# A change to a kernel

A Trainium2 kernel in raw Bass. Each change is traced through the code before it is run; then its result is given, and at the end why.

## The inputs

From the reference program:

~~~python
D_MODEL = 1024
BATCH = 1
SEQ = 128
DEPTH = 1
DEC_BATCH = 1
DEC_SEQ = 512
PAST_LEN = 128
GRID_W = 64
N_HEADS = 8
QK_DIM = 64
V_DIM = 2 * QK_DIM
QK_COLS = N_HEADS * 2 * QK_DIM
V_COLS = N_HEADS * V_DIM
AXIS_DIM = QK_DIM // 2
ROPE_BASE = 10000.0
CONV_W = D_MODEL
CONV_K = 3
N_GROUPS = 4
EXPERTS_PER_GROUP = 4
N_EXPERTS = N_GROUPS * EXPERTS_PER_GROUP
TOP_K = 2
D_EXPERT = 512
Q_BLOCK = 128
IN_COLS = 3 * CONV_W + 2 * QK_COLS + V_COLS + 2 * D_MODEL
EPS = 1e-6
kernel_name = "hybrid_diffusion_conv_diffattn_hmoe_step"
_drawn_inputs = setup_inputs
def setup_inputs(seed: int = 0) -> dict:
    key = jax.random.key(seed)
    ks = jax.random.split(key, 32)
    f32 = jnp.float32
    def nrm(k, shape, scale=1.0):
        return jax.random.normal(k, shape, f32) * scale
    d = D_MODEL
    return {
        "x_prompt": nrm(ks[0], (BATCH, SEQ, d)),
        "x_sample": nrm(ks[1], (DEC_BATCH, DEC_SEQ, d)),
        "cache_k": nrm(ks[2], (DEC_BATCH, DEPTH, PAST_LEN, N_HEADS, 2, QK_DIM)),
        "cache_v": nrm(ks[3], (DEC_BATCH, DEPTH, PAST_LEN, N_HEADS, V_DIM)),
        "c": nrm(ks[4], (DEC_BATCH, d)),
        "c_ctx": nrm(ks[5], (d,)),
        "w_ada": nrm(ks[6], (DEPTH, d, 6 * d), d ** -0.5),
        "b_ada": nrm(ks[7], (DEPTH, 6 * d), 0.02),
        "norm1_g": 1.0 + nrm(ks[8], (DEPTH, d), 0.02),
        "w_in": nrm(ks[9], (DEPTH, d, IN_COLS), d ** -0.5),
        "conv_w": nrm(ks[10], (DEPTH, CONV_K, CONV_W), CONV_K ** -0.5),
        "w_conv_out": nrm(ks[11], (DEPTH, CONV_W, d), CONV_W ** -0.5),
        "q_norm_g": 1.0 + nrm(ks[12], (DEPTH, QK_DIM), 0.02),
        "k_norm_g": 1.0 + nrm(ks[13], (DEPTH, QK_DIM), 0.02),
        "lambda_q1": nrm(ks[14], (DEPTH, QK_DIM), 0.1),
        "lambda_k1": nrm(ks[15], (DEPTH, QK_DIM), 0.1),
        "lambda_q2": nrm(ks[16], (DEPTH, QK_DIM), 0.1),
        "lambda_k2": nrm(ks[17], (DEPTH, QK_DIM), 0.1),
        "subln_g": 1.0 + nrm(ks[18], (DEPTH, V_DIM), 0.02),
        "w_attn_out": nrm(ks[19], (DEPTH, V_COLS, d), V_COLS ** -0.5),
        "w_o": nrm(ks[20], (DEPTH, d, d), d ** -0.5),
        "norm2_g": 1.0 + nrm(ks[21], (DEPTH, d), 0.02),
        "w_grp": nrm(ks[22], (DEPTH, d, N_GROUPS), d ** -0.5),
        "b_grp": nrm(ks[23], (DEPTH, N_GROUPS), 0.01),
        "w_exp": nrm(ks[24], (DEPTH, d, N_EXPERTS), d ** -0.5),
        "b_exp": nrm(ks[25], (DEPTH, N_EXPERTS), 0.01),
        "w1": nrm(ks[26], (DEPTH, N_EXPERTS, d, D_EXPERT), d ** -0.5),
        "w3": nrm(ks[27], (DEPTH, N_EXPERTS, d, D_EXPERT), d ** -0.5),
        "w2": nrm(ks[28], (DEPTH, N_EXPERTS, D_EXPERT, d), D_EXPERT ** -0.5),
    }
def setup_inputs(seed=0):
    import zlib
    import numpy as np
    out = dict(_drawn_inputs(seed))
    spreads = {}
    factors = {'q_norm_g': 6.288,
     'k_norm_g': 2.826,
     'lambda_q1': 8.0,
     'lambda_q2': 4.457,
     'lambda_k2': 3.253,
     'subln_g': 13.319,
     'b_grp': 15.51,
     'b_exp': 14.283,
     'cache_k': 8.0,
     'cache_v': 8.0,
     'norm2_g': 3.943}
    for name, (base, spread) in spreads.items():
        noise = np.random.default_rng([zlib.crc32(name.encode()), seed]).standard_normal(out[name].shape)
        drawn = base * np.exp(spread * noise) if base else spread * noise
        out[name] = __import__('jax').numpy.asarray(drawn.astype(out[name].dtype))
    for name, factor in factors.items():
        out[name] = (out[name] * factor).astype(out[name].dtype)
    return out
~~~

## The kernel

This version passes the check below. Parts that the changes do not touch are left out, as marked.

~~~python
import math
from contextlib import ExitStack
import numpy as np
import concourse.bass as bass
from concourse import mybir
P = 128
D = 1024
N_LAT = 512
N_CTX = 128
T = N_LAT + N_CTX
NT = T // P
CTX = NT - 1
KT = D // P
HEADS = 8
QK = 64
GROUP_HEADS = 4
GROUPS = HEADS // GROUP_HEADS
GW = GROUP_HEADS * P
# ... lines 19 to 32 left out
LANE = 64
# ... lines 34 to 37 left out
ADA_PAIRS = [(0, 2), (1, 3), (4, 5), (6, 7), (8, 9), (10, 11)]
# ... lines 39 to 43 left out
for _name, _n in (("b_ada", 48), ("g1", 8), ("g2", 8), ("conv", 24), ("subln", 1), ("cT", 16), ("tokid", NT)):
# ... lines 45 to 47 left out
for _name, _n in (("qg", 64), ("kg", 64), ("lam", 256), ("b_route", 20), ("desc", 4), ("ebase", 16)):
    ROW[_name] = (sum(n for _, n in ROW.values()), _n)
ROWS = sum(n for _, n in ROW.values())
TIME = (0, 3, 1, 4, 2)
PAIR_TILES = ((3, 1), (4, 2))
PAIR_OFFSET = (64, 192)
# ... lines 54 to 65 left out
FEATURES = [("cc", 0), ("cx", 0), ("cb", 0), ("cc", 1), ("cx", 1), ("cb", 1), ("gc", 0), ("gc", 1), ("cv", 0), ("cv", 1), ("ga", 0), ("ga", 1),
            ("at", 0), ("at", 1)]
FCHUNK = {name: j for j, name in enumerate(FEATURES)}
FJOBS = 2 * len(FEATURES)
PRODUCTS = ("p1", "p6", "p7", "p5", "p2", "p3", "p4")
BANKS = 6
HALF = T // 2
QUARTER = T // 4
# ... lines 74 to 88 stand in the diff
    if _fill[1] == "p1" or _fill[2] == 0:
        FC[_fill] = len(FC) + 1
    if _fill[1] != "p1":
        FEV[_fill] = len(FEV) + 1
def fill_done(q, name, part=None):
    return FILL[(q, name, part)] + 1
def chunk_done(j):
    return max(n for (q, _, _), n in FILL.items() if q // 2 == j) + 1
def fill_bank(q, name, part=None):
    return FILL[(q, name, part)] % BANKS
# ... lines 99 to 112 left out
    return sum(item(i) is not None and not is_wide(i) for i in range(n))
def psum_jobs():
    def xT(k):
        return ("xT", k, "dve" if k % 2 == 0 else "act")
    def T(z):
# ... lines 118 to 126 left out
    first = [("prod", (0, a, "p1"), "act") for a in range(2)]
# ... lines 128 to 160 left out
    last = NT - 1
    return jobs + [("x2T", 2 * last + 1, "act"), ("route", last, "dve"), ("rank", last, "dve")]
JOBS = psum_jobs()
INDEX = {(kind, n): j for j, (kind, n, _) in enumerate(JOBS)}
EMPTIED = [None] * len(JOBS)
_count = {"dve": 0, "act": 0}
for _j in [INDEX[name] for name in START_EMPTIED] + list(range(len(START_EMPTIED), len(JOBS))):
# ... lines 168 to 170 left out
def job_bank(j):
    if JOBS[j][:2] in START_BANK:
        return START_BANK[JOBS[j][:2]]
    if j < INDEX[("wo", 0)]:
        return (j - INDEX[("prod", (3 * (j >= INDEX[("qk", 2 * NT)]) + 2, 0, "p4"))] + 6) % 8
    return 2 * ((j - INDEX[("wo", 0)]) % 4)
# ... lines 177 to 183 left out
COUPLES = EXPERTS // 2
# ... lines 185 to 207 left out
        first, second = (("b", "a") if t + 1 == COUPLES else ("a", "b"))
# ... lines 209 to 225 left out
def build(nc, io):
    f32, i32, u32 = mybir.dt.float32, mybir.dt.int32, mybir.dt.uint32
    ALU, ACT, AX = mybir.AluOpType, mybir.ActivationFunctionType, mybir.AxisListType.X
    mult, add, sub = ALU.mult, ALU.add, ALU.subtract
    with ExitStack() as ctx:
        def sb(name, cols, dt=f32, rows=P):
            return ctx.enter_context(nc.sbuf_tensor(name, [rows, cols], dt))
        def sem(name):
            return ctx.enter_context(nc.semaphore(name))
# ... lines 235 to 249 left out
        ropeC = sb("ropeC", 2 * 4 * 64)
        ropeS = sb("ropeS", 2 * 4 * 64)
# ... lines 252 to 276 left out
        psum = ctx.enter_context(nc.psum_tensor("psum", [P, 4096], f32))
        def psum_at(off):
            return psum[:, off:off + 512]
        Z = 10240
        def at(off, n, rows_=P):
            return arena[0:rows_, off:off + n]
        hT = at(0, KT * T).rearrange("p (k t) -> p k t", k=KT)
# ... lines 284 to 292 left out
        qk_s = [at(Z + 14848 + 512 * b, 512) for b in range(2)]
# ... lines 294 to 302 left out
        oT = at(Z, KT * T).rearrange("p (k t) -> p k t", k=KT)
        uT = at(Z + 5120, KT * T).rearrange("p (k t) -> p k t", k=KT)
        mixT = at(5120, KT * T).rearrange("p (k t) -> p k t", k=KT)
        th = x_sb[:, :].rearrange("p (s k t) -> p s k t", s=4, k=4)
        tu = at(5120, KT * T).rearrange("p (s k t) -> p s k t", s=4, k=4)
        to = at(Z + 5120, KT * T).rearrange("p (s k t) -> p s k t", s=4, k=4)
        merged = at(Z + 10240, KT * T).rearrange("p (k t) -> p k t", k=KT)
        t_m = at(Z + 15360, 2 * T).rearrange("p (a t) -> p a t", a=2)
        u2, u3 = at(Z + 16640, HALF), at(Z + 16960, HALF)
        p1, c22 = ropeC[:, 0:HALF], ropeS[:, 0:HALF]
# ... lines 313 to 331 left out
        part16 = [at(Z + 17232 + 16 * n, EXPERTS) for n in range(10)]
        looked = at(Z, RULES * 2 * NT * EXPERTS).rearrange("p (v n e) -> p v n e", v=RULES, n=2 * NT)
# ... lines 334 to 340 stand in the diff
        wide_hot = [at(Z + 15776 + 4 * TABLE * b, 4 * TABLE).rearrange("p (j e) -> p j e", j=2) for b in range(2)]
        pair_hot = at(Z + 16512, NT * 2 * TILES).rearrange("p (i j e) -> p i j e", i=NT, j=2)
# ... lines 343 to 346 left out
        sg_half, hh_half = ropeS[:, 0:512], hots[:, 0:512]
# ... lines 348 to 353 left out
        raw_slot = [slot[j].rearrange("p (k n) -> p k n", k=KT) for j in range(2)]
        sum_slot = [slot[2 + j].rearrange("p (s k n) -> p s k n", s=4, k=4) for j in range(2)]
# ... lines 356 to 371 left out
        def chunk_src(name):
            kind, n = name
# ... lines 374 to 406 left out
        s_oss, s_osd, s_on = sem("o_squares"), sem("o_sqrt"), sem("o_normed")
        s_rowpack, s_rowsT, s_rowsout = sem("rowpack_ready"), sem("rowsT_copied"), sem("rows_stored")
        s_g1rows, s_m2rows, s_g2rows = sem("gate1_rows"), sem("mod2_rows"), sem("gate2_rows")
        s_fs, s_th, s_tu, s_to = sem("weight_sums_made"), sem("h_sums_made"), sem("u_sums_made"), sem("o_sums_made")
        s_fp, s_fc, s_fev, s_fuse = (sem(n) for n in (
            "feature_product_done", "first_product_copied", "feature_product_read", "first_copy_used"))
        s_used, s_sig, s_oTp, s_oT = sem("feature_job_used"), sem("gates_ready"), sem("o_transposed"), sem("oT_copied")
        s_rowsTp, s_rbias, s_rbias_read = sem("rows_transposed"), sem("router_bias_summed"), sem("router_bias_read")
        s_mixT, s_xback = sem("merged"), sem("x_reloaded")
# ... lines 416 to 438 left out
        block = ctx.enter_context(nc.Block())
# ... lines 440 to 442 left out
        def job_done(eng, kind, n):
            eng.wait_ge(s_job, INDEX[(kind, n)] + 1)
        def job_psum(kind, n):
            bank = 512 * job_bank(INDEX[(kind, n)])
            return psum[:, bank:bank + 512 * len(banks_of(INDEX[(kind, n)]))]
        def product_psum(q, name, part=None):
            bank = 512 * fill_bank(q, name, part)
            return psum[:, bank:bank + (HALF if part is None else 512)]
# ... lines 451 to 460 stand in the diff
            lo = (None, 64, 192, 384, 512)[i]
            return block_[:, :, lo:lo + P]
# ... lines 463 to 477 left out
        def _(sp):
# ... lines 479 to 482 left out
            def load_early(p):
                for half in range(2):
                    for c in range(2):
                        n = 2 * p + c
                        part = early_slot[n].rearrange("p (k n) -> p k n", k=KT)[:, 4 * half:4 * half + 4, :]
                        src = chunk_src(("ada", ADA_PAIRS[p][c]))[:, 4 * half:4 * half + 4, :]
                        sp.dma_start(part, src).then_inc(s_w[n] if half else s_early[p], 16)
            load_early(0)
            sp.dma_start(raw_slot[0][:, 0:4, :], first_q[:, 0:4, :]).then_inc(s_first, 16)
            load_early(1)
            sp.dma_start(raw_slot[0][:, 4:KT, :], first_q[:, 4:KT, :]).then_inc(s_raw[0], 16)
# ... lines 494 to 501 left out
            def load_round(g, r):
                m = 3 * g + r
                sp.dma_start(raw_slot[m % 2], chunk_src(("in", 6 + 2 * r + g))).then_inc(s_raw[m % 2], 16)
# ... lines 505 to 526 left out
            def load_feature(j):
                kind, c = FEATURES[j]
# ... lines 529 to 630 left out
            with sp.If(job > 0):
                sp.wait_ge(s_ofst, job)
                sp.sem_inc(s_ofst, 1)
# ... lines 634 to 636 left out
        def _(pool):
            steps = [0]
            def link(ins):
                steps[0] += 1
                ins.then_inc(s_pool, 1)
                pool.wait_ge(s_pool, steps[0])
# ... lines 643 to 647 left out
            nc.gpsimd.affine_select(out=tri[:, :], in_=tri[:, :], compare_op=ALU.is_ge, fill=1.0, base=0,
                                    pattern=[[-1, P]], channel_multiplier=1).then_inc(s_const, 1)
            nc.gpsimd.iota(ramp[:, :], pattern=[[1, P]], base=0, channel_multiplier=0).then_inc(s_ramp, 1)
            def weight_sum(w, made, step, signal, value):
                w11, w12, w21, w22 = w[:, 0:4, 0:256], w[:, 4:8, 0:256], w[:, 0:4, 256:512], w[:, 4:8, 256:512]
                out, a_, b_, op = ((made[:, 2], w11, w21, sub), (made[:, 0], w21, w22, add), (made[:, 1], made[:, 0], w11, sub),
                                   (made[:, 3], w12, made[:, 1], sub))[step]
                if step >= 2:
# ... lines 656 to 667 stand in the diff
                if (m, step) == (0, 0):
                    pool.wait_ge(s_first, 16)
                elif step == int(m == 0):
                    pool.wait_ge(s_raw[m % 2], 16 * (m // 2 + 1))
                weight_sum(raw_slot[m % 2], sum_slot[m % 2], step, s_ws, 4 * m)
            def rope(z):
# ... lines 674 to 696 left out
                src = qk_n[b].rearrange("p (s x a f) -> p s x a f", s=8, x=2, a=2)
# ... lines 698 to 702 left out
                nc.gpsimd.tensor_tensor(qk_r[b], qk_r[b], qk_s[b], add).then_inc(s_zr, 1)
# ... lines 704 to 706 left out
            for g in range(GROUPS):
                for r in (Q, K):
                    m = 3 * g + r + 1
                    for part in range(NT):
                        rope(round_start(g, r) + part)
                        if part < 4:
                            if part == 0 and m == 2:
                                job_done(pool, "prod", (0, 1, "p4"))
                            if part == 0 and m == 4:
                                pool.wait_ge(s_vprod, len(PRODUCTS))
# ... lines 717 to 723 left out
            for j in range(len(FEATURES)):
                if j == 0:
                    job_done(pool, "prod", (4, 1, "p4"))
                elif j == 1:
                    pool.wait_ge(s_vprod, len(PRODUCTS) * GROUPS)
                    pool.wait_ge(s_fp, fill_done(0, "p1"))
                else:
# ... lines 731 to 739 stand in the diff
            def take_rows(lat, ctx_, signal, value):
                nc.gpsimd.indirect_dma_start(acc, None, io["y_sample"], bass.IndirectOffsetOnAxis(ap=lat, axis=0),
                                             bounds_check=N_LAT - 1, oob_is_err=False).then_inc(signal, 16)
                pool.wait_ge(signal, value)
# ... lines 744 to 826 left out
        def _(act):
# ... lines 828 to 894 left out
            for g in range(GROUPS):
# ... lines 896 to 968 left out
                act.wait_ge(s_vprod, len(PRODUCTS) * g + 1)
                A(first_p, v_psum("p1"), ACT.Copy).then_inc(s_vp1, 1)
# ... lines 971 to 983 left out
            A(rowpackT[:, :], psum[0:48, 3072:3200], ACT.Copy).then_inc(s_rowsT, 1)
            act.wait_ge(s_nv, 16 * GROUPS)
            def oT_copies(q, steps):
                for step in steps:
                    j = oT_step(q, step)
                    if j is not None:
                        i, half = divmod(j, 2)
                        act.wait_ge(s_oTp, j + 1)
                        rows_ = psum_at(3072 + 512 * (j % 2)).rearrange("p (h t) -> p h t", h=4)
                        dst = tile_tokens(oT[:, 4 * half:4 * half + 4, :], i)
                        if i == 0:
                            rows_ = rows_.rearrange("p h (s t) -> p h s t", s=2)
                        A(dst, rows_, ACT.Copy, scale=rowpack[:, 0:1]).then_inc(s_oT, 1)
# ... lines 997 to 1013 stand in the diff
                    A(dst[:, n0, :], dst[:, n0, :], ACT.Sigmoid)
                    act.wait_ge(s_used, q + 1)
# ... lines 1016 to 1022 stand in the diff
                i, half = divmod(j, 2)
                act.wait_ge(s_x2, j + 1)
                A(h2[:, i, 512 * half:512 * (half + 1)], x_sb[:, D * i + 512 * half:D * i + 512 * (half + 1)], ACT.Square,
                  accum_out=stat[:, j:j + 1]).then_inc(s_x2ss, 1)
                evict("x2T", j, x2T[:, i, 4 * half:4 * half + 4, :], job_psum("x2T", j)[:, 0:512].rearrange("p (k t) -> p k t", k=4))
                if half:
                    act.wait_ge(s_x2sum, i + 1)
                    A(stat[:, 3 * NT + i:3 * NT + i + 1], stat[:, 2 * NT + i:2 * NT + i + 1], ACT.Sqrt, bias=eps[:, :],
# ... lines 1031 to 1033 left out
            A(h2[:, CTX, :], gate1[:, 0, :], ACT.Copy, scale=stat[:, 5 * NT - 1:5 * NT]).then_inc(s_last_scaled, 1)
            act.wait_ge(s_rexp_in, 1)
            A(g_exp, g_less, ACT.Exp)
            A(e_exp, e_less, ACT.Exp).then_inc(s_rexp, 1)
# ... lines 1038 to 1040 left out
            def tokens_T(n, half=False):
                act.wait_ge(s_T, n + 1)
                A((xgT_half if half else xgT).rearrange("p k s -> p (k s)"), psum[:, 0:1024], ACT.Copy).then_inc(s_xgT, 1)
            def silu_main(n):
# ... lines 1045 to 1047 left out
                A(sg, gate_psum, ACT.Silu).then_inc(s_sg, 1)
            def silu_half(t):
# ... lines 1050 to 1053 left out
                A(sg_half[up:up + LANE, :], half_psum[gate:gate + LANE, :], ACT.Silu).then_inc(s_sg_half, 1)
            def hidden_T(n):
# ... lines 1056 to 1058 left out
                A(hhT.rearrange("p k s -> p (k s)"), hiddenT_psum, ACT.Copy).then_inc(s_hhT, 1)
            def half_hidden_T(t):
# ... lines 1061 to 1063 left out
                made = half_psum[:, 0:256].rearrange("p (k s) -> p k s", k=4)
                A(hhT_half[:, :, half_base(t):half_base(t) + LANE], made, ACT.Copy).then_inc(s_hhT_half, 1)
            act.wait_ge(s_late, 1)
            A(late_rows, late_psum, ACT.Copy).then_inc(s_late_rows, 1)
# ... lines 1068 to 1070 left out
            A(late_rowsT, late_rows_psum[0:16, 0:P], ACT.Copy).then_inc(s_late_copied, 1)
# ... lines 1072 to 1092 left out
            def more(r, c, k):
# ... lines 1094 to 1096 left out
                A(sg, gate_psum, ACT.Silu).then_inc(s_sg, 1)
                act.wait_ge(s_HT, k + (COUPLES + 1))
                A(hhT.rearrange("p k s -> p (k s)"), hiddenT_psum, ACT.Copy).then_inc(s_hhT, 1)
            more_chunks(act, more)
        @block.vector
        def _(dve):
            V = nc.vector
            steps = [0]
            def link(ins):
                steps[0] += 1
                ins.then_inc(s_dve, 1)
                dve.wait_ge(s_dve, steps[0])
# ... lines 1109 to 1123 left out
            def ada_copy(p):
                job_done(dve, "adaT", p)
                made = job_psum("adaT", p)[:, 0:16].rearrange("p (t l v) -> p l t v", t=4, v=2)
# ... lines 1127 to 1138 left out
            def xT_copy(k):
                job_done(dve, "xT", k)
                for v, (lo, hi) in enumerate(((0, N_LAT), (N_LAT, T))):
                    last = V.tensor_scalar(hT[:, k, lo:hi], job_psum("xT", k)[:, lo:hi], a1[:, 2 * k + v:2 * k + v + 1],
                                           mod[:, 2 * k + v:2 * k + v + 1], mult, add)
                last.then_inc(s_emptied["dve"], 1)
            def token_sums(sums_, src, step, made):
                s11, s12, s21, s22 = (src[:, 4 * d:4 * d + 4, HALF * t:HALF * (t + 1)] for d in range(2) for t in range(2))
                if step:
# ... lines 1148 to 1159 stand in the diff
            dve.wait_ge(s_xn, NT)
            for k in (2, 3):
                emptied(dve, INDEX[("xT", k)])
            token_sums(th, hT, 0, s_th)
# ... lines 1164 to 1173 left out
            V.reduce_sum(neglam[:, 0:2], qk_s[0][:, 0:128].rearrange("p (a n) -> p a n", a=2), axis=AX).then_inc(s_lamx, 1)
# ... lines 1175 to 1191 left out
            def qk_norm(z):
# ... lines 1193 to 1198 left out
                V.reduce_sum(ss, qk_s[b].rearrange("p (s d) -> p s d", d=QK), axis=AX).then_inc(s_ss, 1)
# ... lines 1200 to 1203 left out
                made = job_psum("qk", z)[:, 0:512] if is_plain(z) else kept(i)
                ins = V.tensor_tensor(qk_n[b].rearrange("p (s d) -> p s d", d=QK), made.rearrange("p (s d) -> p s d", d=QK),
                                      rs.unsqueeze(2).to_broadcast([P, 8, QK]), mult)
                if is_plain(z):
                    ins.then_inc(s_emptied["dve"], 1)
# ... lines 1209 to 1233 left out
                read_product(m, a, "p2", kept(early_tile)[:, 0:256], first_p)
                read_product(m, a, "p3", kept(late_tile)[:, 0:256], second_u)
                if m not in (2, 5):
                    dve.sem_inc(s_kept, 1)
                read_product(m, a, "p4", kept(early_tile)[:, 256:512], third_u)
                if m not in (2, 5):
                    dve.sem_inc(s_kept, 1)
            def value_read(g, name, out, value, last=True):
                dve.wait_ge(s_vprod, len(PRODUCTS) * g + PRODUCTS.index(name) + 1)
                ins = V.tensor_tensor(out, v_psum(name), value, add)
# ... lines 1244 to 1246 left out
            for g in range(GROUPS):
# ... lines 1248 to 1282 left out
                def o_copy(n):
                    dve.wait_ge(s_pv, n + 1)
                    if item(n) is None:
                        ov = o_tok[:, CTX, GW * g:GW * (g + 1)].rearrange("p (h n) -> p h n", h=GROUP_HEADS)
                        made = psum[:, 3584:4096].rearrange("p (h n) -> p h n", h=GROUP_HEADS)
# ... lines 1288 to 1290 left out
                    made = 1536 * (n % 2) + 1024 if is_wide(n) else 3840
# ... lines 1292 to 1331 left out
                value_read(g, "p5", kept(late_tile)[:, 256:512], third_u, last=False)
                value_read(g, "p5", second_u, second_u)
                value_read(g, "p2", kept(early_tile)[:, 0:256], first_p)
                value_read(g, "p3", kept(late_tile)[:, 0:256], second_u)
                value_read(g, "p4", kept(early_tile)[:, 256:512], third_u)
                for m in range(3, ITEMS + 3):
# ... lines 1338 to 1340 left out
                    o_copy(n - 3)
                    if m <= ITEMS:
# ... lines 1343 to 1349 stand in the diff
                if i == NT - 1:
                    last.then_inc(s_oss, 1)
                    link(V.tensor_scalar(rowpack[:, 0:1], col("subln"), 1.0 - LAM_INIT, None, mult))
# ... lines 1353 to 1368 left out
            def router_parts(step):
                rw = rwts[:, :].rearrange("p (k n) -> p k n", k=KT)
                if step == 0:
                    dve.wait_ge(s_rwts, 16)
                    dve.wait_ge(s_fp, chunk_done(FCHUNK[("ga", 1)]))
# ... lines 1374 to 1377 left out
                dve.sem_inc(s_rpart, 1)
            def feature_job(q, between):
                kind, c = FEATURES[q // 2]
                n0 = 4 * c + q % 2
# ... lines 1382 to 1407 stand in the diff
                    out = t_m[:, a, lo:hi] if kind == "cx" else factor[:, n, lo:hi]
                    return V.tensor_tensor(out, value, factor[:, n, lo:hi], mult)
# ... lines 1410 to 1434 stand in the diff
                if kind == "at":
# ... lines 1436 to 1448 stand in the diff
            dve.wait_ge(s_nk, 16 * GROUPS)
            dve.wait_ge(s_nv, 16 * GROUPS)
# ... lines 1451 to 1458 stand in the diff
                    for i, when in enumerate((10, 11, 11, 12, 13)):
# ... lines 1460 to 1468 stand in the diff
                        token_sums(tu, uT, 2 * (q % 2) + step, s_tu)
                    if j == FCHUNK[("ga", 0)]:
                        if q % 2 == 0 and step == 0:
                            dve.wait_ge(s_oT, 2 * NT)
                        token_sums(to, oT, 2 * (q % 2) + step, s_to)
                    if q == 2 * FCHUNK[("at", 0)] and step == 0:
# ... lines 1475 to 1481 stand in the diff
            V.tensor_tensor(r_bias.rearrange("p (v n) -> p v n", v=2), psum[:, 3072:3112].rearrange("p (v n) -> p v n", v=2),
                            row("b_route").unsqueeze(1).to_broadcast([P, 2, 20]), add).then_inc(s_rbias_read, 1)
# ... lines 1484 to 1494 left out
                V.tensor_tensor(t_wo, job_psum("wo", j)[:, 0:512], gate1[:, int(i == CTX), 512 * n:512 * (n + 1)],
                                mult).then_inc(s_emptied["dve"], 1)
# ... lines 1497 to 1520 left out
            def choose(i):
                v = int(i == CTX)
                logit, best, first, out = rt[i][:, 100:120], rt[i][:, 120:121], rt[i][:, 121:122], rt[i][:, 122:126]
# ... lines 1524 to 1545 left out
                if i:
                    ins = V.tensor_tensor(tile_upto(i), tile_upto(i - 1), tile_both(i), add)
                else:
                    ins = V.tensor_copy(tile_upto(i), tile_both(i))
# ... lines 1550 to 1792 left out
        def _(pe):
# ... lines 1794 to 1859 left out
                def block(i, d):
                    return raw[:, 4 * d:4 * d + 4, 256 * i:256 * (i + 1)]
                def tokens(d, t):
                    return hT[:, 4 * d:4 * d + 4, HALF * t + off:HALF * t + off + P]
# ... lines 1864 to 2058 left out
            def feature_bank(q, name, part=None):
                g = FILL[(q, name, part)]
                if q == 0 and name in ("p7", "p3"):
                    pe.wait_ge(s_o, ITEMS * GROUPS - (name == "p7"))
                if g >= BANKS:
                    before = FILLS[g - BANKS]
                    if before in FEV:
                        pe.wait_ge(s_fev, FEV[before])
                    else:
                        pe.wait_ge(s_fc, FC[before])
                return product_psum(q, name, part)
            def feature_product(q, name, w, src):
                out = feature_bank(q, name)
# ... lines 2072 to 2091 stand in the diff
                kind, c = FEATURES[j]
                raw, made = raw_slot[j % 2], sum_slot[j % 2]
# ... lines 2094 to 2100 stand in the diff
                        pe.wait_ge(s_tu, 4)
                    if kind == "at":
                        pe.wait_ge(s_oT, 2 * NT)
                        pe.wait_ge(s_to, 4)
                def block(i, d):
                    return raw[:, 4 * d:4 * d + 4, 256 * i + P * a:256 * i + P * (a + 1)]
                def weight_sum(s):
                    return made[:, s, :, P * a:P * (a + 1)]
                def tokens(d, t):
                    return src[:, 4 * d:4 * d + 4, HALF * t:HALF * (t + 1)]
# ... lines 2111 to 2122 left out
                            last = tr(psum[:, 3072 + 512 * (n % 2) + P * h:3200 + 512 * (n % 2) + P * h], o_tok[:, i, lo:lo + P], ident[:, :])
                        last.then_inc(s_oTp, 1)
# ... lines 2125 to 2136 stand in the diff
                if q == 2 * FCHUNK[("at", 0)] + 1:
                    pe.wait_ge(s_rpart, 1)
                    mm(psum[:, 3072:3112], ones[:, :], r_part, start=True, stop=True).then_inc(s_rbias, 1)
            last_job = FJOBS - 1
            pe.wait_ge(s_fc, FC[(last_job, "p1", None)])
            def wo_part(j, ps, part, steps=range(4)):
                i, n = divmod(j, 2)
                w = o_slot[n]
                pe.wait_ge(s_w[O_SLOT[n]], 32)
                pe.wait_ge(s_mixT, 2 + 2 * part)
                for k in (4 * part + step for step in steps):
                    last = mm(ps[:, 0:512], mixT[:, k, P * i:P * (i + 1)], w[:, k, :], start=(k == 0), stop=(k == KT - 1))
# ... lines 2149 to 2173 left out
            def count(tiles):
                pe.wait_ge(s_upto, tiles)
                mm(count_psum[tiles - NT + 1], ones[:, :], rt[tiles - 1][:, 48:64], start=True, stop=True).then_inc(s_count, 1)
# ... lines 2177 to 2433 left out
~~~

## The check

Each version is built for the chip and then run in the instruction-level simulator with its race detector on. The run must end, and the outputs must be finite and agree with the reference within bounds. A version can fail by a data race, a semaphore race, a deadlock, NaN or inf, wrong values, a read of memory that it has not written, or a refusal by the build. The simulator fills memory that was never written with NaN and refuses most reads of bytes that still belong to an earlier tile.

## Change 1, to the kernel above

~~~diff
--- before.py
+++ after.py
@@ -74,15 +74,23 @@
 ROUND_LOADS = 16 * 3 * GROUPS // 2
 O_SLOT, LATE_SLOT = (2, 0), (1, 3)
 EARLIER = (32, 32, 0, 0, 32, 32)
-DEEP = "p4"
 PARTS = (("p1", "p6"), ("p7", "p5"), ("p2", "p3", "p4"))
+WIDER = range(1, 6)
+def deep_names(j):
+    return ("p7", "p5", "p4") if j in WIDER else ("p4",)
 FILLS = []
-for _q in range(FJOBS):
-    for _name in PRODUCTS:
-        if _name != DEEP:
-            FILLS.append((_q, _name, None))
-        elif _q % 2 == 0:
-            FILLS += [(_q, _name, _part) for _part in range(len(PARTS))]
+SUMS_DONE = {}
+_sums = 0
+for _j in range(len(FEATURES)):
+    SUMS_DONE[(_j, "first")] = _sums = _sums + 4
+    for _name in deep_names(_j):
+        SUMS_DONE[(_j, _name)] = _sums = _sums + 4
+    for _q in (2 * _j, 2 * _j + 1):
+        for _name in PRODUCTS:
+            if _name not in deep_names(_j):
+                FILLS.append((_q, _name, None))
+            elif _q % 2 == 0:
+                FILLS += [(_q, _name, _part) for _part in range(len(PARTS))]
 FILL = {fill: n for n, fill in enumerate(FILLS)}
 FC, FEV = {}, {}
 for _fill in FILLS:
@@ -334,7 +342,11 @@
         ten = [at(Z + 1024 + 10 * n, 2 * NT) for n in range(5)]
         hots = sb("slot_one_hots", 2 * SLOTS + T)
         first_p, second_u, third_u = at(9728, 256), at(9984, 256), hots[:, 512:768]
-        deep = hots[:, 256:256 + T]
+        deep = {"p4": hots[:, 256:256 + T], "p7": at(Z + 10240, T), "p5": at(Z + 10240 + T, T)}
+        wider_w = {name: at(Z + 10240 + 2 * T + 768 * n, 768).rearrange("p (s k f) -> p s k f", s=3, k=2) for n, name in enumerate(("p7", "p5"))}
+        wider_t = {"p7": at(Z + 14336 - 1280, 1280).rearrange("p (s k t) -> p s k t", s=4, k=2),
+                   "p5": at(Z + 14336, 960).rearrange("p (s k t) -> p s k t", s=3, k=2)}
+        wider_last = (ropeC[:, HALF:HALF + QUARTER], ropeS[:, HALF:HALF + QUARTER])
         lanes_c = hots[:, 0:KT * ADA_LANE].rearrange("p (k l) -> p k l", l=ADA_LANE)
         hot_homes = [hots[:, 512:768], ropeS[:, 0:256], ropeS[:, 256:512], ropeC[:, 256:512], at(Z + 3584, 2 * SLOTS)]
         slot_hot = [home.rearrange("p (j s) -> p j s", j=2) for home in hot_homes]
@@ -451,10 +463,24 @@
         def v_psum(name):
             bank = 3072 + 512 * ((PRODUCTS.index(name) + 1) % 2)
             return psum[:, bank:bank + 256]
-        def deep_weights(w, n):
-            return w[:, 2 * (n // 2):2 * (n // 2) + 2, 256 + P * (n % 2):256 + P * (n % 2 + 1)]
-        def deep_tokens(src, n):
-            return src[:, 2 * (n // 2):2 * (n // 2) + 2, HALF + QUARTER * (n % 2):HALF + QUARTER * (n % 2 + 1)]
+        def deep_weights(name, raw, made):
+            if name == "p4":
+                w11, w21, w12, w22 = (raw[:, 4 + 2 * d:6 + 2 * d, 256 + P * i:256 + P * (i + 1)] for d in range(2) for i in range(2))
+                return w11, w12, w21, w22, [raw[:, 2 * (n // 2):2 * (n // 2) + 2, 256 + P * (n % 2):256 + P * (n % 2 + 1)] for n in range(4)]
+            w = made[:, {"p7": 2, "p5": 0}[name]]
+            w11, w21, w12, w22 = (w[:, 2 * d:2 * d + 2, P * i:P * (i + 1)] for d in range(2) for i in range(2))
+            new = wider_w[name]
+            return w11, w12, w21, w22, [w21, new[:, 0], new[:, 1], new[:, 2]]
+        def deep_tokens(name, src, sums_):
+            s_ = sums_[:, {"p4": 3, "p7": 2, "p5": 0}[name]]
+            s11, s12, s21, s22 = ([s_[:, 2 * d + k, QUARTER * t:QUARTER * (t + 1)] for k in range(2)] for d in range(2) for t in range(2))
+            if name == "p4":
+                new = [[src[:, 2 * (n // 2) + k, HALF + QUARTER * (n % 2):HALF + QUARTER * (n % 2 + 1)] for k in range(2)] for n in range(4)]
+            else:
+                new = [[wider_t[name][:, n, k] for k in range(2)] for n in range(4 if name == "p7" else 3)]
+                if name == "p5":
+                    new.append(list(wider_last))
+            return s11, s12, s21, s22, new
         def tile_tokens(block_, i):
             if i == 0:
                 return block_.rearrange("p k (s t) -> p k s t", s=2)[:, :, :, 0:64]
@@ -656,12 +682,16 @@
                     pool.wait_ge(signal, value + step)
                 nc.gpsimd.tensor_tensor(out[:, 0:2], a_[:, 0:2], b_[:, 0:2], op)
                 nc.gpsimd.tensor_tensor(out[:, 2:4], a_[:, 2:4], b_[:, 2:4], op).then_inc(signal, 1)
-            def deep_weight_sum(w, step, value):
-                w11, w12, w21, w22 = (w[:, 4 + 2 * d:6 + 2 * d, 256 + P * i:256 + P * (i + 1)] for i in range(2) for d in range(2))
-                made = [deep_weights(w, n) for n in range(4)]
+            def deep_weight_sum(name, j, step):
+                w11, w12, w21, w22, made = deep_weights(name, raw_slot[j % 2], sum_slot[j % 2])
                 out, a_, b_, op = ((made[2], w11, w21, sub), (made[0], w21, w22, add), (made[1], made[0], w11, sub),
                                    (made[3], w12, made[1], sub))[step]
-                if step != 1:
+                value = SUMS_DONE[(j, name)] - 4
+                if step == 0:
+                    pool.wait_ge(s_fs, SUMS_DONE[(j, "first")])
+                    if name != "p4" and j > WIDER[0]:
+                        pool.wait_ge(s_fp, fill_done(2 * j - 2, name, len(PARTS) - 1))
+                else:
                     pool.wait_ge(s_fs, value + step)
                 nc.gpsimd.tensor_tensor(out, a_, b_, op).then_inc(s_fs, 1)
             def round_sum(m, step):
@@ -731,9 +761,10 @@
                     pool.wait_ge(s_fp, chunk_done(j - 2))
                 pool.wait_ge(s_raw[j % 2], 16 * (j // 2 + 1) + ROUND_LOADS)
                 for step in range(4):
-                    weight_sum(raw_slot[j % 2], sum_slot[j % 2], step, s_fs, 8 * j)
-                for step in range(4):
-                    deep_weight_sum(raw_slot[j % 2], step, 8 * j + 4)
+                    weight_sum(raw_slot[j % 2], sum_slot[j % 2], step, s_fs, SUMS_DONE[(j, "first")] - 4)
+                for name in deep_names(j):
+                    for step in range(4):
+                        deep_weight_sum(name, j, step)
             def gather(b, index, signal):
                 nc.gpsimd.indirect_dma_start(xg[b], None, h2_dram, bass.IndirectOffsetOnAxis(ap=index, axis=0),
                                              bounds_check=T - 1, oob_is_err=False).then_inc(signal, 16)
@@ -997,17 +1028,18 @@
             def feature_job(q):
                 kind, c = FEATURES[q // 2]
                 n0 = 4 * c + q % 2
-                act.wait_ge(s_fp, fill_done(q, "p1"))
-                if q:
-                    act.wait_ge(s_fuse, q)
-                A(p1, product_psum(q, "p1"), ACT.Copy).then_inc(s_fc, 1)
-                oT_copies(q, range(0, 6))
-                if q % 2 == 0:
-                    act.wait_ge(s_fp, fill_done(q, DEEP, 0))
-                    if q:
-                        act.wait_ge(s_used, q)
-                    A(deep[:, 0:QUARTER], product_psum(q, DEEP, 0)[:, 0:QUARTER], ACT.Copy).then_inc(s_fc, 1)
-                oT_copies(q, range(6, 7))
+                for step, name in enumerate(PRODUCTS):
+                    if name == "p1":
+                        act.wait_ge(s_fp, fill_done(q, "p1"))
+                        if q:
+                            act.wait_ge(s_fuse, q)
+                        A(p1, product_psum(q, "p1"), ACT.Copy).then_inc(s_fc, 1)
+                    elif q % 2 == 0 and name in deep_names(q // 2):
+                        act.wait_ge(s_fp, fill_done(q, name, 0))
+                        if q:
+                            act.wait_ge(s_used, q)
+                        A(deep[name][:, 0:QUARTER], product_psum(q, name, 0)[:, 0:QUARTER], ACT.Copy).then_inc(s_fc, 1)
+                    oT_copies(q, range(step, step + 1))
                 if kind in ("gc", "ga"):
                     dst = {"gc": merged, "ga": mixT}[kind]
                     act.wait_ge(s_fev, FEV[(q, "p3", None)])
@@ -1016,7 +1048,7 @@
                     A(dst[:, n0 + 2, :], dst[:, n0 + 2, :], ACT.Sigmoid).then_inc(s_sig, 1)
             for q in range(FJOBS):
                 feature_job(q)
-                if q == 2:
+                if q == 3:
                     act.wait_ge(s_oss, 1)
                     A(ostat[:, 40:80], ostat[:, 0:40], ACT.Sqrt, bias=eps[:, :], scale=1.0 / P).then_inc(s_osd, 1)
             for j in range(2 * NT):
@@ -1148,12 +1180,13 @@
                     dve.wait_ge(made, step)
                 a_, b_ = ((s12, s11), (s22, sums_[:, 0]), (s22, s12), (s21, sums_[:, 1]))[step]
                 V.tensor_tensor(sums_[:, step], a_, b_, sub).then_inc(made, 1)
-            def deep_token_sums(sums_, src, step, made):
-                s11, s12, s21, s22 = (sums_[:, 3, 2 * d:2 * d + 2, QUARTER * t:QUARTER * (t + 1)] for d in range(2) for t in range(2))
-                out = [deep_tokens(src, n) for n in range(4)]
-                dve.wait_ge(made, 4 + step)
+            def deep_token_sums(name, sums_, src, step, made, value):
+                s11, s12, s21, s22, out = deep_tokens(name, src, sums_)
+                dve.wait_ge(made, value + step)
                 a_, b_ = ((s12, s11), (s22, out[0]), (s22, s12), (s21, out[1]))[step]
-                V.tensor_tensor(out[step], a_, b_, sub).then_inc(made, 1)
+                for k in range(2):
+                    last = V.tensor_tensor(out[step][k], a_[k], b_[k], sub)
+                last.then_inc(made, 1)
             first_scale(0)
             xT_copy(0)
             xT_copy(2)
@@ -1343,7 +1376,7 @@
                         mix(n - 1)
             def o_squares(i):
                 for half in range(2):
-                    tmp = qk_s[half]
+                    tmp = at(Z + 15360 + 512 * half, 512)
                     o_v = o_tok[:, i, 512 * half:512 * (half + 1)]
                     link(V.tensor_tensor(tmp, o_v, o_v, mult))
                     last = V.reduce_sum(ostat[:, 8 * i + 4 * half:8 * i + 4 * half + 4], tmp.rearrange("p (h n) -> p h n", h=4), axis=AX)
@@ -1382,26 +1415,39 @@
                 n1 = n0 + 2
                 factor = {"cx": uT, "cb": uT, "cv": merged, "at": mixT}.get(kind)
                 plain = {"cc": uT, "gc": merged, "ga": mixT}.get(kind)
-                def read(name, out, value):
-                    dve.wait_ge(s_fp, fill_done(q, name))
-                    return V.tensor_tensor(out, product_psum(q, name), value, add)
                 def has_read(name, part=None):
-                    dve.wait_ge(s_fev, FEV[(q, name, part)])
-                def join_deep():
-                    quarters = deep.rearrange("p (n t) -> p n t", n=4)
-                    x0, x1, x2 = (quarters[:, n, :] for n in range(3))
-                    parts = [product_psum(q, DEEP, part) for part in range(len(PARTS))]
-                    dve.wait_ge(s_fc, FC[(q, DEEP, 0)])
+                    if (q, name, part) in FEV:
+                        dve.wait_ge(s_fev, FEV[(q, name, part)])
+                def join_deep(name):
+                    x = deep[name]
+                    x4 = x.rearrange("p (n t) -> p n t", n=4)
+                    x0, x1, x2 = (x4[:, n, :] for n in range(3))
+                    parts = [product_psum(q, name, part) for part in range(len(PARTS))]
+                    dve.wait_ge(s_fc, FC[(q, name, 0)])
                     V.tensor_tensor(x1, parts[0][:, QUARTER:2 * QUARTER], x0, add).then_inc(s_fev, 1)
-                    has_read(DEEP, 0)
-                    dve.wait_ge(s_fp, fill_done(q, DEEP, 1))
+                    has_read(name, 0)
+                    dve.wait_ge(s_fp, fill_done(q, name, 1))
                     link(V.tensor_tensor(x2, parts[1][:, 0:QUARTER], x1, add))
                     s5 = parts[1][:, QUARTER:2 * QUARTER].unsqueeze(1).to_broadcast([P, 2, QUARTER])
-                    V.tensor_tensor(quarters[:, 1:4:2, :], s5, quarters[:, 1:3, :], add).then_inc(s_fev, 1)
-                    has_read(DEEP, 1)
-                    dve.wait_ge(s_fp, fill_done(q, DEEP, 2))
-                    V.tensor_tensor(deep[:, 0:3 * QUARTER], parts[2][:, 0:3 * QUARTER], deep[:, 0:3 * QUARTER], add).then_inc(s_fev, 1)
-                    has_read(DEEP, 2)
+                    V.tensor_tensor(x4[:, 1:4:2, :], s5, x4[:, 1:3, :], add).then_inc(s_fev, 1)
+                    has_read(name, 1)
+                    dve.wait_ge(s_fp, fill_done(q, name, 2))
+                    V.tensor_tensor(x[:, 0:3 * QUARTER], parts[2][:, 0:3 * QUARTER], x[:, 0:3 * QUARTER], add).then_inc(s_fev, 1)
+                    has_read(name, 2)
+                def read(name, *sums_):
+                    if name in deep_names(q // 2):
+                        if q % 2 == 0:
+                            join_deep(name)
+                        product = deep[name][:, HALF * (q % 2):HALF * (q % 2 + 1)]
+                    else:
+                        dve.wait_ge(s_fp, fill_done(q, name))
+                        product = product_psum(q, name)
+                    for out, value in sums_:
+                        last = V.tensor_tensor(out, product, value, add)
+                    if name in deep_names(q // 2):
+                        link(last)
+                    else:
+                        last.then_inc(s_fev, 1)
                 def block(n, lo, hi, kept):
                     return kept if plain is None else plain[:, n, lo:hi]
                 def times(n, a, lo, hi, value):
@@ -1410,25 +1456,23 @@
                 if q == 2 * FCHUNK[("cv", 0)] or q == 2 * FCHUNK[("at", 0)]:
                     dve.wait_ge(s_sig, 4 if kind == "cv" else 8)
                 dve.wait_ge(s_fc, FC[(q, "p1", None)])
-                read("p6", u2, p1).then_inc(s_fev, 1)
+                read("p6", (u2, p1))
                 between(0)
                 has_read("p6")
-                read("p7", u3, u2).then_inc(s_fev, 1)
+                read("p7", (u3, u2))
                 between(1)
                 has_read("p7")
-                read("p5", block(n1, HALF, T, c22), u3)
-                read("p5", u2, u2).then_inc(s_fev, 1)
+                read("p5", (block(n1, HALF, T, c22), u3), (u2, u2))
                 has_read("p5")
                 if factor is not None:
                     times(n1, 1, HALF, T, c22)
-                ins = read("p2", block(n0, 0, HALF, p1), p1)
-                ins.then_inc(s_fev, 1)
+                read("p2", (block(n0, 0, HALF, p1), p1))
                 has_read("p2")
                 if factor is not None:
                     times(n0, 0, 0, HALF, p1).then_inc(s_fuse, 1)
                 else:
                     dve.sem_inc(s_fuse, 1)
-                read("p3", block(n0, HALF, T, u2), u2).then_inc(s_fev, 1)
+                read("p3", (block(n0, HALF, T, u2), u2))
                 has_read("p3")
                 if factor is not None:
                     ins = times(n0, 0, HALF, T, u2)
@@ -1436,13 +1480,11 @@
                     link(ins)
                     V.tensor_tensor(mixT[:, n0, :], mixT[:, n0, :], merged[:, n0, :], add)
                     V.tensor_tensor(mixT[:, n1, HALF:T], mixT[:, n1, HALF:T], merged[:, n1, HALF:T], add)
-                if q % 2 == 0:
-                    join_deep()
-                ins = V.tensor_tensor(block(n1, 0, HALF, u3), deep[:, HALF * (q % 2):HALF * (q % 2 + 1)], u3, add)
+                read("p4", (block(n1, 0, HALF, u3), u3))
                 if factor is not None:
-                    link(ins)
-                    ins = times(n1, 1, 0, HALF, u3)
-                ins.then_inc(s_used, 1)
+                    times(n1, 1, 0, HALF, u3).then_inc(s_used, 1)
+                else:
+                    dve.sem_inc(s_used, 1)
                 dve.wait_ge(s_used, q + 1)
                 if kind == "at":
                     V.tensor_tensor(mixT[:, n1, 0:HALF], mixT[:, n1, 0:HALF], merged[:, n1, 0:HALF], add).then_inc(s_mixT, 1)
@@ -1451,8 +1493,12 @@
             def work_between(q):
                 def between(step):
                     j = q // 2
-                    if q < 3 and 2 * q + step < NT:
-                        o_squares(2 * q + step)
+                    if 1 <= 2 * q + step <= NT:
+                        o_squares(2 * q + step - 1)
+                    if j == WIDER[0] - 1:
+                        name = ("p7", "p5")[q % 2]
+                        for n in range(2 * step, 2 * step + 2):
+                            deep_token_sums(name, th, hT, n, s_th, 8 + 4 * (q % 2))
                     if q and FEATURES[(q - 1) // 2][0] == "cx":
                         n = 4 * FEATURES[(q - 1) // 2][1] + (q - 1) % 2 + 2 * step
                         conv(n, step)
@@ -1460,9 +1506,9 @@
                         if 2 * q + step == when:
                             o_norm(i)
                     if j == FCHUNK[("gc", 1)]:
-                        deep_token_sums(tu, uT, 2 * (q % 2) + step, s_tu)
+                        deep_token_sums("p4", tu, uT, 2 * (q % 2) + step, s_tu, 4)
                     if j == FCHUNK[("ga", 1)]:
-                        deep_token_sums(to, oT, 2 * (q % 2) + step, s_to)
+                        deep_token_sums("p4", to, oT, 2 * (q % 2) + step, s_to, 4)
                     if j == FCHUNK[("gc", 0)]:
                         if q % 2 == 0 and step == 0:
                             dve.wait_ge(s_oTp, 2 * NT)
@@ -1475,7 +1521,7 @@
                         router_parts(0)
                 return between
             for step in range(4):
-                deep_token_sums(th, hT, step, s_th)
+                deep_token_sums("p4", th, hT, step, s_th, 4)
             for q in range(FJOBS):
                 feature_job(q, work_between(q))
             dve.wait_ge(s_rbias, 1)
@@ -2072,20 +2118,17 @@
                 for k in range(4):
                     last = mm(out, w[:, k, :], src[:, k, :], start=(k == 0), stop=(k == 3))
                 last.then_inc(s_fp, 1)
-            def deep_product(q, raw, src, sums_):
-                def block(i, d):
-                    return raw[:, 4 + 2 * d:6 + 2 * d, 256 + P * i:256 + P * (i + 1)]
-                def tokens(d, t):
-                    return sums_[:, 3, 2 * d:2 * d + 2, QUARTER * t:QUARTER * (t + 1)]
-                operands = {"p1": (block(0, 0), tokens(0, 0)), "p6": (deep_weights(raw, 1), deep_tokens(src, 1)),
-                            "p7": (deep_weights(raw, 2), deep_tokens(src, 2)), "p5": (deep_weights(raw, 0), deep_tokens(src, 0)),
-                            "p2": (block(0, 1), tokens(1, 0)), "p3": (deep_weights(raw, 3), tokens(1, 1)), "p4": (block(1, 1), deep_tokens(src, 3))}
+            def deep_product(q, name, raw, made, src, sums_):
+                w11, w12, w21, w22, w_sum = deep_weights(name, raw, made)
+                s11, s12, s21, s22, t_sum = deep_tokens(name, src, sums_)
+                operands = {"p1": (w11, s11), "p6": (w_sum[1], t_sum[1]), "p7": (w_sum[2], t_sum[2]), "p5": (w_sum[0], t_sum[0]),
+                            "p2": (w12, s21), "p3": (w_sum[3], s22), "p4": (w22, t_sum[3])}
                 for part, names in enumerate(PARTS):
-                    out = feature_bank(q, DEEP, part)
-                    for n, name in enumerate(names):
-                        w, t = operands[name]
+                    out = feature_bank(q, name, part)
+                    for n, inner in enumerate(names):
+                        w, t = operands[inner]
                         for k in range(2):
-                            last = mm(out[:, QUARTER * n:QUARTER * (n + 1)], w[:, k, :], t[:, k, :], start=(k == 0), stop=(k == 1))
+                            last = mm(out[:, QUARTER * n:QUARTER * (n + 1)], w[:, k, :], t[k], start=(k == 0), stop=(k == 1))
                     last.then_inc(s_fp, 1)
             def feature_job(q):
                 j, a = divmod(q, 2)
@@ -2094,7 +2137,7 @@
                 src, sums_ = {"cv": (uT, tu), "at": (oT, to)}.get(kind, (hT, th))
                 if a == 0:
                     pe.wait_ge(s_raw[j % 2], 16 * (j // 2 + 1) + ROUND_LOADS)
-                    pe.wait_ge(s_fs, 8 * j + 4)
+                    pe.wait_ge(s_fs, SUMS_DONE[(j, "first")])
                     pe.wait_ge(s_th, 4)
                     if kind == "cv":
                         pe.wait_ge(s_used, 2 * FCHUNK[("cb", 1)] + 2)
@@ -2125,12 +2168,12 @@
                 operands = {"p1": (block(0, 0), tokens(0, 0)), "p6": (weight_sum(1), sums_[:, 1]), "p7": (weight_sum(2), sums_[:, 2]),
                             "p5": (weight_sum(0), sums_[:, 0]), "p2": (block(0, 1), tokens(1, 0)), "p3": (weight_sum(3), tokens(1, 1))}
                 for step, name in enumerate(PRODUCTS):
-                    if name != DEEP:
+                    if name not in deep_names(j):
                         feature_product(q, name, *operands[name])
                     elif a == 0:
-                        pe.wait_ge(s_fs, 8 * j + 8)
-                        pe.wait_ge({"cv": s_tu, "at": s_to}.get(kind, s_th), 8)
-                        deep_product(q, raw, src, sums_)
+                        pe.wait_ge(s_fs, SUMS_DONE[(j, name)])
+                        pe.wait_ge({"cv": s_tu, "at": s_to}.get(kind, s_th), {"p4": 8, "p7": 12, "p5": 16}[name])
+                        deep_product(q, name, raw, made, src, sums_)
                     between(step)
             for q in range(FJOBS):
                 feature_job(q)
~~~

### Trace

1. Hunks in order.
 - Constants: `DEEP` becomes `deep_names(j)`, wider for chunks 1 to 5. `FILLS` is built per chunk, and `SUMS_DONE` counts `s_fs`.
 - Buffers: new `deep["p7"]`, `deep["p5"]`, `wider_w`, `wider_t` in the arena, and `wider_last` in `ropeC`/`ropeS`.
 - `deep_weights` and `deep_tokens` return named quadrants and made operands.
 - Pool: `deep_weight_sum(name, j, step)` gets new `s_fs` values and a new `s_fp` wait. Its loop covers every deep name.
 - ACT: quarter copies per deep name, `oT_copies` one step at a time, the `ostat` Sqrt after q = 3.
 - DVE: token sums are split over k, the `o_squares` temporary moves, `join_deep(name)` and `read` are rebuilt, `s_used` signalling changes, and `work_between` moves the squares and adds token sums.
 - PE: `deep_product` by name, with `s_fs` and `s_th` waits by name.

2. Where do the new buffers lie? Offsets from Z:
 - `deep["p7"]` 10240–10880, `deep["p5"]` 10880–11520.
 - `wider_w` 11520–12288 and 12288–13056.
 - `wider_t["p7"]` 13056–14336, `wider_t["p5"]` 14336–15296.
 They are disjoint and all inside `merged` (10240–15360). `wider_last` is columns 320–480 of 512-column tensors, beside `p1` and `c22` at 0–320. Shapes: 768/(3·2) = 128, 1280/(4·2) = 160, 960/(3·2) = 160. Each matches its operand.

3. Does `merged` get written while these are live? FEATURES puts `gc` at chunks 6 and 7, so the first write is at q = 12. DVE's first one is `merged[:, 2, 320:640]`, after a wait on p5's fill of q = 12. PE read `wider_w` and `wider_t` last at q = 10, and the Trainium skill states that matmuls complete in program order. DVE's own last reads of `deep` at q = 11 are closed by `link(last)`.

4. Fill numbering. Chunk 0 has p1, p6, p7, p5, p2, p3, then p4 parts, so banks 0 to 5 are first used exactly as before and the q = 0 `s_o` waits on p7 and p3 still guard banks 2 and 5. Chunk 0, q = 0 uses fills 0–8 and q = 1 uses 9–14. At q = 2: p1 = 15, p6 = 16, p7 = 17–19, p5 = 20–22, p2 = 23, p3 = 24, p4 = 25–27. At q = 3: p1, p6, p2, p3 = 28–31.
 Is `FEV` order DVE's order? DVE increments for p6, three times in `join_deep("p7")`, three for p5, then p2, p3, three for p4. This is the fill order. In an odd job a deep `read` increments nothing, and `has_read` skips a missing key. `FC` order is p1, p7 part 0, p5 part 0, p4 part 0, which is ACT's order.

5. Can the six banks close a cycle? At q = 2, p5 part 1 (fill 21) reuses p1's bank and waits `FC`. Part 2 (22) waits the p6 read. p2 (23) waits p7 part 0. DVE joins p7 with fills 17–19 and ACT's copy, which waits `s_used` 2 from job 1. Every predecessor is earlier work. Part 0's bank is read by ACT and then by DVE, and `dve.wait_ge(s_fc, FC[(q, name, 0)])` keeps the two apart.

6. ACT's `oT_copies(q, range(step, step + 1))` now follows the copy of that name. PE also does the product and then `between(step)`. At a middle job, q = 6, step 2, PE has issued all p7 parts and ACT has copied part 0 before waiting for that step's transpose. DVE's `between(1)`, holding the last `o_norm` (2q + step = 13), comes after p7's join, whose fills PE issues before its own `between(2)`. A transpose at step 1 needing that norm would have blocked p7 before too. `oT_step` is left out, but the reordering adds no backward edge by itself.

7. Pool sums. `SUMS_DONE`: chunk 0 gives 4, 8; chunk 1 gives first 12, p7 16, p5 20, p4 24; chunk 2 starts at 28. For p7 of chunk 1 value = 12, steps 1–3 wait 13, 14, 15. Order: made[2] = w11−w21, made[0] = w21+w22 in place, made[1] = made[0]−w11, made[3] = w12−made[1].
 Does the in-place overwrite of sum 2 or sum 0 hurt someone? In a wide chunk neither a = 0 nor a = 1 calls `feature_product` for p7 or p5, and first-level step 2, which reads sum 0, is covered by the wait on `"first"`. p4's in-place targets are the raw quadrant K 0–3, columns 256–511, which PE's blocks (0,0) and (0,1) do not touch.

8. Reuse of `wider_w`. For chunk 2 pool waits `fill_done(2, "p7", 2)` = 20 before its first write, and PE needs only chunk 1's sums for that. The last trip, chunk 5, waits on q = 8. `sum_slot` reuse remains behind `chunk_done(j - 2)`. Operands are SBUF, legal for GpSimd.

9. Weight naming: the generators now run d outside and i inside and unpack w11, w21, w12, w22; the old ran i outside and unpacked w11, w12, w21, w22. Both give w12 = (i 0, d 1). `operands` repeats the old pairing: p6 with index 1, p7 with 2, p5 with 0, p3 with w_sum[3] and s22, p4 with w22 and t_sum[3]. For p7 weights are sum 2 and tokens `th` sum 2; for p5 both are 0. These match `weight_sum(2)`/`sums_[:, 2]` and the p5 pair of the first level.

10. Token sums. p4: `s_th` 4 → 8 before the loop. q = 0: p7, n = 0, 1 at step 0 and 2, 3 at step 1, 8 → 12. q = 1: p5 from 12 → 16. PE waits 8, 12, 16. Of each k pair only the second instruction increments. DVE is strict FIFO in the Trainium skill, so the last one's completion follows the first's, the same form as `xT_copy`. `th` sums 0 and 2 are never overwritten by the p4 step, which writes into `hT`.

11. The `join_deep` result: quarters 0, 1 are weight half 0 and quarters 2, 3 half 1; `deep[name][:, 320*a:320*(a+1)]` gives 128 rows by 320 tokens for a. ACT's next overwrite at q = 4 waits `s_used` 4, posted after job 3's last use. `s_used` increments once per job in both branches. p5's two outputs end in a link or `has_read("p5")` before `times` reads `c22`.

12. The `o_squares` temporary is at Z + 15360–16384, inside `t_m`. Indices: (0,1) → 0, (1,0) → 1, (1,1) → 2, (2,0) → 3, (2,1) → 4. Job 2 is `cx`; its first `t_m` write is after `between(1)`, and tile 4 ends in a linked instruction on the same queue. The move is needed, since `qk_s[0]` (14848–15360) overlaps `wider_t["p5"]`. ACT's Sqrt after q = 3 waits `s_oss` from q = 2; the first `o_norm` is at q = 5.

13. What else holds Z + 10240–15296 at the start? PE's attention reads precede fill 0. DVE's writes at q = 0 follow `s_nk` and `s_nv`. Pool's first write of `wider_w` (11520–13056) has `s_vprod` 14, `fill_done(0, "p1")` and the four first sums in front, but no `s_nk`/`s_nv` wait in the chunk loop and no DVE edge for the last `o_copy`. Would a staging buffer or attention temporary there race? The arena lines that place them are left out, as are the bodies of `conv` and `o_norm`, so no fault can be pinned here.

14. Weighing: counts, banks, operands and orders agree in every printed line. The riskiest new access is pool's first write of `wider_w` at chunk 1; the printed line nearest to closing it is `pool.wait_ge(s_fp, fill_done(0, "p1"))`, which orders it after PE's attention reads. The residual doubt is a race with an unseen neighbour. The forecast is a pass.

Verdict before the run: it passes the check (chance of passing: 71 in 100).

### Result

The version failed with a data race.

~~~text
PsumBankConflict: PSUM bank conflict (core 0): PE WRITE(psum) and the earlier DVE READ(psum) both use PSUM bank 0, partitions 0-31, and nothing orders them: the earlier instruction is DVE instruction #857 and engine PE is only synchronized with DVE instructions through #852.
Prior Instruction I-4528 : DVE TensorTensor wait:S[feature_product_done]>=217 out=[dt.float32@arena_set+27200:[[27648, 128], [1, 320]]] in=[dt.float32@psum_set:[[4096, 128], [1, 320]], dt.float32@arena_set+26880:[[27648, 128], [1, 320]]] op=AluOpType.add  update:S[feature_product_read]++1
Current Instruction I-8216 :  PE Matmult wait:S[merged]>=2 out=[dt.float32@psum_set:[[4096, 128], [1, 512]]] in=[dt.float32@weight_ring_set+8192:[[16384, 128], [1, 512]], dt.float32@arena_set+5120:[[27648, 128], [1, 128]]] start_tensor_calc=True stop_tensor_calc=False tile_size=(128, 128) tile_position=(0, 0) 
~~~

## Trying a fix

The message sets PE's first `wo` matmul (wait `merged` >= 2, PSUM bank 0) against DVE's earlier read of the same bank. DVE's output arena+27200 is `u3` (Z + 16960) and its input 26880 is `u2`, so this is `read("p7", (u3, u2))` of q = 27, waiting for fill count 217. The old list had 28*6 + 14*3 = 210 fills, so job 27 began at 204 with p1 in bank 0, which the `s_fc` wait covers. `WIDER` adds two fills in each of five chunks: 220. Job 27 is now 214 to 219, in banks 4, 5, 0, 1, 2, 3, and p7 (216) owns bank 0. The new `FILLS` loop set this off. The job after `wo` 0 uses bank 2, now p2's. A wait for p3, the last `s_fev` read, covers every such bank.

~~~diff
--- before.py
+++ after.py
@@ -2183,4 +2183,5 @@
             last_job = FJOBS - 1
             pe.wait_ge(s_fc, FC[(last_job, "p1", None)])
+            pe.wait_ge(s_fev, FEV[(last_job, "p3", None)])
             def wo_part(j, ps, part, steps=range(4)):
                 i, n = divmod(j, 2)
~~~

The p3 read carries the last `s_fev` increment, and DVE issues it after the reads of p6, p7, p5 and p2, so all six fill banks are free before any `wo` write; p1 keeps its `s_fc` wait. In the printed lines DVE needs nothing from `wo` before that read, so no cycle appears. The remaining risk is a later fault that this conflict hid, in left-out tail code or in values. A pass is likely. Chance of passing: 85 in 100.

The patched version passed the check.

The run confirms that waiting for the p3 read removes the bank 0 race, without a chip run. The patch gives more order than the reported fault needs: the p7 read frees bank 0. Whether a later `wo` job also needs the p5, p2 or p3 read rests on lines that are left out. Lost is the overlap of `wo` 0 with the p5, p2 and p3 reads. The kept `s_fc` wait is now redundant.

## Why change 1 failed

The Trainium skill's PSUM page gives the rule: two engines' accesses to one bank × quadrant must be kept apart, else `PSUM_COLLISION` with wrong reads. Before the change ACT's copy of the last p1 was the last use of that bank by a fill, so one wait on ACT was enough. An early matmul could also replace p7 itself. A chip would be harmed when timing allows; not run.

The trace in hindsight. No step visited the hand-over from feature fills to `wo` jobs. Step 4 said "banks 0 to 5 are first used exactly as before" and numbered fills only through q = 3; the last job was never numbered. It was assumed that consumers of `FILL` which the diff leaves alone stayed right. `last_job = FJOBS - 1` and the wait after it are printed in the kernel, outside the hunks of change 1, as is `return 2 * ((j - INDEX[("wo", 0)]) % 4)`. Comparing the two, with job 27 numbered, would have shown that bank 0 now belongs to p7 while the guard waits for p1, in bank 4.

Step 5's examples recount correctly, but treated only reuse inside `feature_bank`. Step 14's "counts, banks, operands and orders agree in every printed line" is false. The worry of step 13 about `wider_w` was not what the message reports, and the patched version keeps that write unchanged and passes.

To carry over. When a change alters the number or order of fills in a rotating set of PSUM banks, number the last job too, and check that the waits after the rotation still order each takeover of a bank after the last access to it, by whichever engine.
